# A change to a kernel

A Trainium2 kernel in raw Bass. Each change is traced through the code before it is run; then its result is given, and at the end why.

## The inputs

From the reference program:

~~~python
D_MODEL = 1024
BATCH = 1
SEQ = 512
DEPTH = 2
DEC_BATCH = 8
DEC_SEQ = 8
PAST_LEN = 512
PAGE_SIZE = 128
N_HEADS = 16
HEAD_DIM = D_MODEL // N_HEADS
N_A_LAYERS = DEPTH // 2
N_B_LAYERS = DEPTH - N_A_LAYERS
CONV_A_WIDTH = 31
FFN_CONV_WIDTH = 3
D_FF = ((8 * D_MODEL // 3 + 255) // 256) * 256
Q_BLOCK = 128
EPS = 1e-6
SB_BIAS_INIT = -7.0
kernel_name = 'yoco_conformer_stickbreak_decoder_step'
_drawn_inputs = setup_inputs
def setup_inputs(seed: int = 0) -> dict:
    key = jax.random.key(seed)
    ks = iter(jax.random.split(key, 40))
    def nrm(shape, scale):
        return jax.random.normal(next(ks), shape, jnp.float32) * scale
    def gain(shape):
        return 1.0 + nrm(shape, 0.05)
    n_pages = PAST_LEN // PAGE_SIZE
    n_used = DEC_BATCH * n_pages
    n_phys = n_used + n_used // 4
    page_table = jax.random.permutation(next(ks), n_phys)[:n_used].reshape(DEC_BATCH, n_pages).astype(jnp.int32)
    hd = N_HEADS * HEAD_DIM
    return {
        'x_prompt': nrm((BATCH, SEQ, D_MODEL), 1.0),
        'x_sample': nrm((DEC_BATCH, DEC_SEQ, D_MODEL), 1.0),
        'c_prompt': nrm((BATCH, D_MODEL), 1.0),
        'c_sample': nrm((DEC_BATCH, D_MODEL), 1.0),
        'state_conv_a': nrm((N_A_LAYERS, DEC_BATCH, CONV_A_WIDTH - 1, D_MODEL), 0.5),
        'state_ffn_conv': nrm((DEPTH, DEC_BATCH, FFN_CONV_WIDTH - 1, D_FF), 1.0),
        'cache_k': nrm((n_phys, PAGE_SIZE, N_HEADS, HEAD_DIM), 1.0),
        'cache_v': nrm((n_phys, PAGE_SIZE, N_HEADS, HEAD_DIM), 1.0),
        'page_table': page_table,
        'w_ada': nrm((DEPTH, D_MODEL, 6 * D_MODEL), D_MODEL ** -0.5),
        'b_ada': nrm((DEPTH, 6 * D_MODEL), 0.02),
        'g_pre_mix': gain((DEPTH, D_MODEL)),
        'g_post_mix': gain((DEPTH, D_MODEL)),
        'g_pre_ffn': gain((DEPTH, D_MODEL)),
        'g_post_ffn': gain((DEPTH, D_MODEL)),
        'w_a_in': nrm((N_A_LAYERS, D_MODEL, 2 * D_MODEL), D_MODEL ** -0.5),
        'w_a_dw': nrm((N_A_LAYERS, CONV_A_WIDTH, D_MODEL), CONV_A_WIDTH ** -0.5),
        'b_a_dw': nrm((N_A_LAYERS, D_MODEL), 0.02),
        'ln_a_g': gain((N_A_LAYERS, D_MODEL)),
        'ln_a_b': nrm((N_A_LAYERS, D_MODEL), 0.02),
        'w_a_out': nrm((N_A_LAYERS, D_MODEL, D_MODEL), D_MODEL ** -0.5),
        'g_kv': gain((D_MODEL,)),
        'w_kv': nrm((D_MODEL, 2 * hd), D_MODEL ** -0.5),
        'w_q': nrm((N_B_LAYERS, D_MODEL, hd), 0.5 * D_MODEL ** -0.5),
        'w_o': nrm((N_B_LAYERS, hd, D_MODEL), hd ** -0.5),
        'b_sb': SB_BIAS_INIT + nrm((N_B_LAYERS, N_HEADS), 0.1),
        'w_ffn_up': nrm((DEPTH, D_MODEL, 2 * D_FF), D_MODEL ** -0.5),
        'w_ffn_dw': nrm((DEPTH, FFN_CONV_WIDTH, D_FF), FFN_CONV_WIDTH ** -0.5),
        'b_ffn_dw': nrm((DEPTH, D_FF), 0.02),
        'w_ffn_down': nrm((DEPTH, D_FF, D_MODEL), D_FF ** -0.5),
    }
def setup_inputs(seed=0):
    import zlib
    import numpy as np
    out = dict(_drawn_inputs(seed))
    spreads = {}
    factors = {'ln_a_b': 3.499, 'b_ffn_dw': 5.696}
    for name, (base, spread) in spreads.items():
        noise = np.random.default_rng([zlib.crc32(name.encode()), seed]).standard_normal(out[name].shape)
        drawn = base * np.exp(spread * noise) if base else spread * noise
        out[name] = __import__('jax').numpy.asarray(drawn.astype(out[name].dtype))
    for name, factor in factors.items():
        out[name] = (out[name] * factor).astype(out[name].dtype)
    return out
~~~

## The kernel

This version passes the check below. Parts that the changes do not touch are left out, as marked.

~~~python
from collections import namedtuple
from contextlib import ExitStack
import numpy as np
import concourse.bass as bass
from concourse import mybir
F32 = mybir.dt.float32
F32R = mybir.dt.float32r
BF16 = mybir.dt.bfloat16
I32 = mybir.dt.int32
ALU = mybir.AluOpType
ACT = mybir.ActivationFunctionType
P = 128
D = 1024
C = D // P
TP = 512
NS, TS = 8, 8
TT = TP + NS * TS
HALF = TT // 2
# ... lines 19 to 21 left out
FF = 2816
FC = FF // P
FH = FC // 2
# ... lines 25 to 47 left out
PIECES = 2 * C
# ... lines 49 to 54 left out
X_LOADS = 4
RING = 3
# ... lines 57 to 79 left out
def _blocks_in_order():
# ... lines 81 to 93 left out
    up, down = list(range(C)), list(range(C))[::-1]
# ... lines 95 to 106 left out
FIRST, FINAL = {}, {}
for _b, _bl in enumerate(BLOCKS):
    FIRST.setdefault((_bl.phase, _bl.layer, _bl.half), _b)
    FINAL[_bl.phase, _bl.layer, _bl.half] = _b
V0, K1, Q0, Q1, O0 = (FIRST[k] for k in (("v", 0, None), ("k", 0, 1), ("q", 0, 0), ("q", 0, 1), ("o", 0, 0)))
UP0, UP1 = FIRST["up", 0, 0], FIRST["up", 1, 0]
V_EARLY = 4
# ... lines 114 to 116 left out
    at = {}
# ... lines 118 to 125 left out
        elif not kept and key not in held:
# ... lines 127 to 136 left out
LOAD, LOAD_FIRST, SLOT, PRIOR = _loads()
# ... lines 138 to 142 left out
SLOT[KEY_SLOT_LOAD] = C + 1
# ... lines 144 to 175 left out
NORM_STEPS = [(0, n, None) for n in FIRST_CHUNKS]
# ... lines 177 to 181 left out
STEP = {key: o for o, key in enumerate(NORM_STEPS)}
# ... lines 183 to 218 left out
        for out, at in ((made, k), (rounded, k - 1), (low, k - 2)):
# ... lines 220 to 222 left out
def query_steps(b):
    made, split = [], []
    for h, start in ((0, K1), (1, Q0)):
# ... lines 226 to 236 left out
def trunk_kernel(nc, x_in, c_in, par_in, b_sb_in, w_ada, w_k8, w_down, state_a, state_f,
                 cache_kt, cache_v, page_table, y_out, conv_a_p, conv_a_s, ffn_tails, k_out, v_out):
    with ExitStack() as ctx:
        cursor = [16512]
        def place(name, shape, dtype=F32, at=None):
            size = int(np.prod(shape[1:])) * (2 if dtype == BF16 else 4)
            size = (size + 31) // 32 * 32
            here = cursor[0] if at is None else at[0]
            if at is None:
                cursor[0] += size
            else:
                at[0] += size
                assert at[0] <= at[1], (name, at)
            return nc.alloc_sbuf_tensor_at(name, shape, dtype, offset=here)
# ... lines 251 to 254 left out
        def sem(name):
            return ctx.enter_context(nc.semaphore(name))
        x = place("x", [P, C, TT])
        raw_off = cursor[0]
        raw = [place(f"raw{s}", [P, FH * P]) for s in range(RING)]
        w_off = cursor[0]
        w_hi = [place(f"w_hi{s}", [P, FH * P], F32R) for s in range(RING)]
        w_lo = [place(f"w_lo{s}", [P, FH * P], F32R) for s in range(RING)]
        h_off = cursor[0]
        h_hi = place("h_hi", [P, C, TT], F32R)
        h_lo = place("h_lo", [P, C, TT], F32R)
# ... lines 266 to 276 left out
        ident = place("ident", [P, P], BF16)
        mask = place("mask", [P, P], BF16)
        mask_new = place("mask_new", [P, NS * TS], BF16)
        eps_col = place("eps_col", [P, 1])
        rs = place("rs", [P, TT])
        pages = place("pages", [1, NS * PAGES], I32)
        four_diag = place("four_diag", [P, ADA_TILES, NB])
        y_off = cursor[0]
        y = place("y", [P, C, TT])
        tri_at = [y_off, y_off + C * TT * 4]
        tri_f = place("tri_f", [P, P], at=tri_at)
        neg_ones_f = place("neg_ones_f", [P, P], at=tri_at)
        q_t = place("q_t", [P, PAIRS, TT], at=[y_off, y_off + C * TT * 4])
        wide = region(2 * FC * HALF * 4)
        at = wide()
        for n in range(RING, C + 1):
            w_hi.append(place(f"w_hi{n}", [P, C * P], F32R, at=at))
            w_lo.append(place(f"w_lo{n}", [P, C * P], F32R, at=at))
        act_hi = place("act_hi", [P, FC, HALF], F32R, at := wide())
        act_lo = place("act_lo", [P, FC, HALF], F32R, at)
        u_p = place("u_p", [P, C, WA - 1 + TP], at=(at := wide()))
        diag = place("diag", [P, DIAG_TILE, P], at=at)
        tap_sum = place("tap_sum", [P, TP], at=at)
        first_at = wide()
        ada_u = [place(f"ada_u{j}", [P, C * P], at=first_at) for j in range(6)]
        assert at[0] <= first_at[0]
        at[0] = first_at[0]
        u_s = place("u_s", [P, C, NS, WA - 1 + TS], at=at)
        ada_w = [place(f"ada_w{s}", [P, C * P], at=at) for s in range(ADA_RING)]
        last_at = [y_off + 2 * P * 4 * 2, y_off + C * TT * 4]
        ada_first = ada_w + ada_u
        ada_first += [place(f"ada_y{j}", [P, C * P], at=last_at) for j in range(4)]
        ada_first += [place(f"ada_s{j}", [P, C * P], at=[o, o + C * P * 4])
                      for j, o in enumerate((w_off + 2 * FH * P * 4, w_off + 5 * FH * P * 4))]
        ada_own = [place(f"ada_h{j}", [P, C * P], at=[h_off + j * C * P * 4, h_off + (j + 1) * C * P * 4])
                   for j in range(len(OWN_TILE))]
        ident_sum = place("ident_sum", [P, P], at=[h_off, h_off + P * P * 4])
# ... lines 314 to 319 stand in the diff
        att_from = at[0]
        temp = region(229368 // 32 * 32 - cursor[0])
        at = temp()
        y_sq = [place(f"y_sq{j}", [P, HALF], at=at) for j in range(2)]
        y_sum = [place(f"y_sum{h}", [P, HALF], at=at) for h in range(2)]
# ... lines 325 to 327 left out
        hn_s = place("hn_s", [P, C, NS * TS], at=at)
        shared = at[0] - temp()[0]
        s_prod = place("s_prod", [P, NS, TS, WA], at=temp())
        h_first = place("h_first", [P, 2, TP], at=temp())
        tap_prod = [place(f"tap_prod{j}", [P, TP], at=temp(NS * TS * WA * 4 + j * TP * 4)) for j in range(PRODS - 1)]
        c_raw = place("c_raw", [P, C, NB], at=temp())
        sq = place("sq", [P, 2, TT], at=temp(4 * HALF * 4))
        sig = place("sig", [P, TT], at=(at := temp(shared)))
        odd_taps = place("odd_taps", [P, TP], at=at)
        mod_t = place("mod_t", [P, 4 * P], at=at)
        c_act = place("c_act", [P, C, 32], at=at)
        tap_prod.append(place(f"tap_prod{PRODS - 1}", [P, TP], at=list(at)))
        sq_ln = [place("sq_ln0", [P, TT], at=temp(shared)), place("sq_ln1", [P, TT], at=at)]
# ... lines 341 to 346 stand in the diff
        ge = place("ge", [P, HALF], at=at)
        prod = place("prod", [P, HALF], at=at)
        tails = place("tails", [P, FC, (1 + NS) * 2], at=at)
        f_state = place("f_state", [P, FC, NS * 2], at=at)
        at = [att_from, temp()[1]]
# ... lines 352 to 359 left out
        sp_new = place("sp_new", [P, PAIRS, NS * TS], at=at)
        key_at = at[0]
        k_page = [place(f"k_page{t}", [P, PAIRS * PAGE], at=at) for t in range(2)]
        w_hi.append(place(f"w_hi{C + 1}", [P, C * P], F32R, at=[key_at, key_at + C * P * 4]))
        w_lo.append(place(f"w_lo{C + 1}", [P, C * P], F32R, at=[key_at + C * P * 4, key_at + 2 * C * P * 4]))
# ... lines 365 to 368 left out
        at = behind_raw(0)
        ident_f = place("ident_f", [P, P], at=at)
        att_st = place("att_st", [P, PAIRS, 2, TS], at=at)
        sp_st = place("sp_st", [P, PAIRS, 2, TS], at=at)
        o_seq = place("o_seq", [P, 2 * P], at=behind_raw(1))
        q_seq = place("q_seq", [P, PAIRS, 4 * TS], at=behind_raw(2))
        s_one, s_two = ((RING_SLOT[O_LOAD] + n) % RING for n in (1, 2))
        k_page += [place(f"k_page{2 + t}", [P, PAIRS * PAGE], at=ring_at(raw_off, (O_LOAD + 2 * t) % RING)) for t in range(2)]
        v_page = [place(f"v_page{t}", [P, D], at=ring_at(w_off, n))
                  for t, n in enumerate((s_one, s_two, RING + s_one, RING + s_two))]
        ps = ctx.enter_context(nc.psum_tensor("ps", [P, 8, 512], F32))
# ... lines 380 to 386 left out
        def seq(ap):
            return ap.rearrange("p (s t) -> p s t", s=NS)
        def seq_all(tile):
            return tile[:, :, TP:TT].rearrange("p c (s t) -> p c s t", s=NS)
        def by_seq(ap):
            return ap.unsqueeze(3).to_broadcast([P, C, NS, TS])
# ... lines 393 to 398 left out
        w_in = [sem(f"w_in{s}") for s in range(RING)]
        s_hi, s_lo, gemm_done = sem("w_hi_made"), sem("w_lo_made"), sem("block_multiplied")
# ... lines 401 to 420 left out
        hn_made, hn_seq, silu_made, h_hi_ready, h_ready = (
            sem(n) for n in ("hn_made", "hn_seq_step", "silu_made", "h_hi_ready", "h_ready"))
        taps, conv_seq, conv_centred, pads_ready = (
            sem(n) for n in ("taps_added", "seq_taps_added", "conv_centred", "pads_zeroed"))
        cv_tap, conv_done, gelu_done = sem("cv_tap"), sem("conv_done"), sem("gelu_done")
        edge_put, tail_saved = sem("gate_edge_put"), sem("tail_saved")
        prod_done, act_hi_done, act_ready = sem("prod_done"), sem("act_hi_done"), sem("act_ready")
# ... lines 428 to 434 stand in the diff
        z_done, exped, capped, lned, sp_done, suffixed, att_done, av_done = (
            sem(n) for n in ("z_done", "exp_done", "exp_capped", "ln_done", "softplus_done", "suffix_added",
                             "att_done", "av_done"))
        sp_hi_done, sp_lo_done = sem("softplus_hi"), sem("softplus_lo")
# ... lines 439 to 450 left out
        def v_bank(half, t):
            return ((6, 7, 0, 1, 2), (4, 5, 6, 7, 0))[half][t]
# ... lines 453 to 456 left out
        def gate_number(bl):
            return (2 * bl.layer + bl.half) * FC + bl.unit // 2
# ... lines 459 to 464 left out
        def _(sp):
            for j in range(X_LOADS):
                pair = slice(C // X_LOADS * j, C // X_LOADS * (j + 1))
                sp.dma_start(x[:, pair, :], x_in[:, pair, :]).then_inc(s_x[j], 16)
            def ada_piece(n):
# ... lines 470 to 472 left out
                if n in OWN_TILE or n in OWN_AGAIN:
# ... lines 474 to 477 left out
                    else:
                        sp.wait_ge(gemm_done, 2 * C)
# ... lines 480 to 484 left out
            def weights(n):
                bl = BLOCKS[LOAD_FIRST[n]]
                src = w_down if bl.phase == "down" else w_k8
                if n >= RING:
                    sp.wait_ge(s_lo, n - RING + 1)
                sp.dma_start(raw[n % RING][:, 0:bl.k * P], src[bl.row]).then_inc(w_in[n % RING], 16)
# ... lines 491 to 498 left out
            for b in range(2 * C):
# ... lines 500 to 502 left out
                weights(RING + b)
            for n in range(piece, OWN_AGAIN.stop):
                ada_piece(n)
            for n in range(RING + 2 * C, 2 * RING + 2 * C):
# ... lines 507 to 509 left out
            for n in range(2 * RING + 2 * C, O_LOAD + 2):
# ... lines 511 to 516 left out
            for i in range(1, NS):
# ... lines 518 to 520 left out
            sp.wait_ge(k_used, NS)
            for n in range(O_LOAD + 2, LOADS):
                weights(n)
            for c in (N_CHAINS - 2, N_CHAINS - 1):
                lo, hi = half_cols(CHAINS[c].half)
                for p in range(C // 2):
                    if c < N_CHAINS - 1:
                        sp.wait_ge(x_ready, c * (C // 2) + p + 1)
                    elif p < SUM_PAIRS:
# ... lines 530 to 535 left out
        def _(pe):
            flat = ps[:].rearrange("p b c -> p (b c)")
            def bank_wait(b):
                for kind, k, count in FREE[b]:
                    pe.wait_ge((pair_free if kind == "pair" else bank_free)[k], count)
            def norm_wait(norm, kb, h):
                pe.wait_ge(h_ready, STEP[norm, kb, h] + 1)
            def both_halves(b, kbs=range(C)):
                s = SLOT[LOAD[b]]
                if 0 in kbs:
                    pe.wait_ge(s_lo, LOAD[b] + 1)
# ... lines 547 to 553 left out
                if C - 1 in kbs:
                    mm.then_inc(gemm_done, 1)
            def one_half(b, ready=None, kbs=None):
                bl, s = BLOCKS[b], SLOT[LOAD[b]]
                lo, hi = half_cols(bl.half)
                down = bl.phase == "down"
                kbs = range(bl.k) if kbs is None else kbs
                if 0 in kbs:
                    pe.wait_ge(s_lo, LOAD[b] + 1)
# ... lines 563 to 574 left out
                if bl.k - 1 in kbs:
                    mm.then_inc(gemm_done, 1)
# ... lines 577 to 598 left out
            def ada_piece(n):
                kb, h = n % PIECES // 2, n % 2
# ... lines 601 to 665 left out
            for q in range(QUARTERS):
                pe.wait_ge(first_seq_low, q + 1)
                for kb in (q, q + C // 2):
                    norm_wait(0, kb, None)
# ... lines 670 to 701 left out
            def square_sum(h, p):
                pe.wait_ge(sq_ready, h * (C // 2) + p + 1)
                pair = two(sq_ln[p % 2][:])
                for j in range(2):
                    mm = pe.matmul(ps[:, 2 * STAT + h, 0:HALF], lhsT=mean_w[:], rhs=pair[:, j, :],
# ... lines 707 to 720 left out
            def next_block(b):
                bl = BLOCKS[b]
                ready = None
                if bl.phase in ("a_out", "k", "q") and bl.pos == 0:
                    ready = lambda kb: norm_wait(NORM_OF[bl.phase], kb, bl.half)
                elif bl.phase == "up" and bl.pos == 0:
                    ready = lambda kb: norm_wait(5 if bl.layer else 2, kb, bl.half)
                elif bl.phase == "down" and bl.pos == 0:
                    ready = lambda kb: pe.wait_ge(act_ready, (2 * bl.layer + bl.half) * FC + bl.part * FH + kb + 1)
                before = [c for c, ch in enumerate(CHAINS) if ch.norm in (2, 5) and not ch.half and b - ch.ended == ch.x_stat + 1]
# ... lines 731 to 737 left out
            for kb in range(C):
                norm_wait(1, kb, 0)
                for b in range(2 * C, 2 * C + RING):
                    one_half(b, kbs=(kb,))
                if kb % 2 == 0:
                    square_sum(1, kb // 2)
                else:
                    late_pieces(2)
            def up_pair(b):
                bl = BLOCKS[b]
                for kb in range(C):
                    norm_wait(5 if bl.layer else 2, kb, bl.half)
                    one_half(b, kbs=(kb,))
                    if kb == C - 1:
                        y_stat(4 * bl.layer + 1)
                    one_half(b + 1, kbs=(kb,))
                chain_stats(b)
                chain_stats(b + 1)
            for b in range(2 * C + RING, V0):
                if b in (UP0, UP0 + 1):
                    if b == UP0:
                        up_pair(b)
                    continue
                if b == 2 * C + 3:
                    turn_group(GROUPS - 2)
                elif b == 2 * C + 7:
# ... lines 764 to 767 left out
            def v_block(n, tiles):
                b = V0 + n
                pe.wait_ge(s_lo, LOAD[b] + 1)
                for j in range(2):
                    kb = 2 * (n % 4) + j
# ... lines 773 to 787 stand in the diff
                    x_stat(3)
            for b in range(V0 - 4, V0):
                pe.wait_ge(bank_free[BANK[b]], DRAINED[b])
            pe.wait_ge(rs_ready, STAT_AT[3, "x"] + 1)
            for n in range(V_EARLY):
# ... lines 793 to 804 stand in the diff
                if i > 0:
                    pe.wait_ge(att_done, 2 * i)
                for c in range(4):
                    at, n = chunk_cols(c)
                    for j in range(2):
                        r, b0 = slice(HD * j, HD * j + HD), 3 * j * 512
# ... lines 811 to 813 left out
                for j in range(2):
                    b0 = 3 * j * 512
                    for c in range(4):
                        at, n = chunk_cols(c)
                        mm = pe.matmul(flat[:, b0 + at:b0 + at + P], lhsT=ident[:], rhs=mask[:],
                                       start=False, stop=True, skip_group_check=True)
                    mm.then_inc(z_done, 1)
            def suffix_part(j, i, low):
                b0, part = 3 * j * 512, (sp_lo if low else sp_hi)[j]
                pe.wait_ge(sp_lo_done if low else sp_hi_done, 2 * i + (j + 1))
                for c in range(4):
                    at, n = chunk_cols(c)
                    pe.matmul(flat[:, b0 + at:b0 + at + n], lhsT=tri_r[:], rhs=part[:, at:at + n],
                              start=False, stop=True, skip_group_check=True)
                for c in range(3):
                    at = chunk_cols(c)[0]
                    for c2 in range(c + 1, 4):
                        at2, n2 = chunk_cols(c2)
                        mm = pe.matmul(flat[:, b0 + at + (c2 - c) * P:b0 + at + (c2 - c) * P + n2],
                                       lhsT=neg_ones_r[:], rhs=part[:, at2:at2 + n2],
# ... lines 834 to 836 left out
            def av_pair(i):
# ... lines 838 to 840 left out
                for c in range(4):
                    at, n = chunk_cols(c)
                    for j in range(2):
                        mm = pe.matmul(ps[HD * j:HD * j + HD, 6, c * P:TP],
                                       lhsT=v_n[:, c, i * P + HD * j:i * P + HD * j + HD],
# ... lines 846 to 868 left out
                pe.matmul(ps[:, 7, :], lhsT=tri_r[:].bitcast(F32), rhs=att_s[:], start=False, stop=True, skip_group_check=True)
                pe.wait_ge(seq_later, PAGES * (i + 1))
                mm = pe.matmul(ps[:, 7, :], lhsT=neg_ones_r[:].bitcast(F32), rhs=z_seq[:], start=False, stop=True,
                               skip_group_check=True)
                mm.then_inc(seq_suffixed, 1)
# ... lines 874 to 880 stand in the diff
                        pe.wait_ge(v_in[c], 16 * i + 16)
                    for j in range(4):
                        w = (att_s[:, c * P:(c + 1) * P] if c < PAGES else staged)[:, 32 * j:32 * j + 32]
                        v = (v_page[c] if c < PAGES else v_n[:, 4])[:, 256 * j:256 * j + 256]
# ... lines 885 to 887 left out
            def turn_output(i):
                pe.wait_ge(seq_o_copied, i + 1)
                columns = ident_f[:].rearrange("p (j a b) -> p j a b", a=2, b=2 * TS)
# ... lines 891 to 894 left out
            def new_scores():
                for b in (Q1 + C - 2, Q1 + C - 1):
                    pe.wait_ge(bank_free[BANK[b]], DRAINED[b])
                for p in range(PAIRS):
                    for j in range(2):
                        r = slice(HD * j, HD * j + HD)
                        mm = pe.matmul(ps[r, 7, p * 64:(p + 1) * 64], lhsT=k_t[r, p, TP:TT], rhs=q_t[r, p, TP:TT],
# ... lines 902 to 904 left out
                for j in range(2):
                    r = slice(HD * j, HD * j + HD)
# ... lines 907 to 909 left out
                for j in range(2):
                    r = slice(HD * j, HD * j + HD)
                    mm = pe.matmul(ps[r, 7, :], lhsT=ident[0:64, 0:64],
# ... lines 913 to 915 left out
            def new_suffix():
                pe.wait_ge(new_step, 6)
                for j in range(2):
                    r = slice(HD * j, HD * j + HD)
# ... lines 920 to 923 left out
            for n in range(C):
                next_block(Q1 + n)
                if n == 1:
                    pe.wait_ge(buffers_free, 1)
                    pe.wait_ge(v_act, 6)
                    pe.wait_ge(v_dve, 4)
# ... lines 930 to 932 left out
                elif n in (4, 5):
# ... lines 934 to 976 left out
            for b in range(O0 + 1, len(BLOCKS)):
                if b == O0 + C:
                    pe.wait_ge(seq_bank_free, NS)
# ... lines 980 to 994 left out
        def _(act):
# ... lines 996 to 1000 left out
            def split(n):
                s, cols = n % RING, BLOCKS[LOAD_FIRST[n]].k * P
                act.wait_ge(w_in[s], 16 * (n // RING) + 16)
# ... lines 1004 to 1010 left out
                if PRIOR[n] >= 0:
                    act.wait_ge(gemm_done, PRIOR[n] + 1)
                act.activation(w_hi[SLOT[n]][:, 0:cols], raw[s][:, 0:cols], ACT.Copy).then_inc(s_hi, 1)
# ... lines 1014 to 1017 left out
            def h_step(norm, n, h):
# ... lines 1019 to 1024 left out
                if norm == 4:
                    act.wait_ge(gemm_done, Q0 if h else K1)
                if n is None:
                    act.activation(h_hi[:, :, TP:TT], hn_s[:], ACT.Copy).then_inc(h_hi_ready, 1)
                    return
                lo, hi = half_cols(h) if norm == 3 else prompt_cols(h)
                if norm == 3:
                    act.activation(h_hi[:, n, lo:hi], hn[o % HN][:, 0:hi - lo], ACT.Copy).then_inc(h_hi_ready, 1)
# ... lines 1033 to 1041 left out
            def silu_hi(n, h):
# ... lines 1043 to 1045 left out
                act.activation(h_hi[:, n, lo:hi], hn[o % HN][:], ACT.Copy).then_inc(h_hi_ready, 1)
            def first_seq_round(q):
                act.wait_ge(first_seq_made, q + 1)
                act.activation(pair_of(h_hi, q)[:, :, TP:TT], pair_of(hn_s, q), ACT.Copy).then_inc(first_seq_hi, 1)
# ... lines 1050 to 1055 left out
            def copy_group(g):
                act.wait_ge(ada_done, PIECES * (g + 1))
                act.wait_ge(mod_turned, g)
                act.activation(mod_t[:], ps[:, 7 if g == GROUPS - 1 else 6, :], ACT.Copy).then_inc(mod_copied, 1)
# ... lines 1060 to 1103 left out
            for i in range(C):
                act.wait_ge(gemm_done, 2 * i + 1)
# ... lines 1106 to 1120 left out
                if i == C - 1:
                    act.wait_ge(gemm_done, 2 * C)
# ... lines 1123 to 1183 left out
            def chain_steps(b):
                for c, ch in enumerate(CHAINS):
# ... lines 1186 to 1188 left out
                    if ch.norm is None:
                        continue
# ... lines 1191 to 1200 left out
            def drain_y(b):
# ... lines 1202 to 1207 left out
                act.wait_ge(gemm_done, b + 1)
# ... lines 1209 to 1213 left out
                ins = act.activation(y[:, n, lo:hi], bank[:, 0:hi - lo], ACT.Copy, scale=g_mod[r % 2][:, n, 0:1])
                if bl.half:
                    ins = act.activation(y[:, n, TP:TT], bank[:, HP:HALF], ACT.Copy)
                ins.then_inc(bank_free[BANK[b]], 1)
            def drain_gate(b):
                bl, g = BLOCKS[b], gate_number(BLOCKS[b])
                f, bank = bl.layer * FC + bl.unit // 2, ps[:, BANK[b], 0:HALF]
                act.wait_ge(gemm_done, b + 1)
                if g >= 2:
                    act.wait_ge(conv_done, g - 1)
                    act.wait_ge(tail_saved, g - 1)
                if bl.half == 0:
                    act.activation(g_pad[g % 2][:, 2:2 + HALF], bank, ACT.Copy)
                else:
                    act.activation(g_pad[g % 2][:, 2:2 + HP], bank[:, 0:HP], ACT.Copy)
                    act.activation(g_seq[g % 2][:, :, 2:2 + TS], seq(bank[:, HP:HALF]), ACT.Copy)
# ... lines 1230 to 1233 left out
            def drain_value(b):
                g = gate_number(BLOCKS[b])
                act.wait_ge(gemm_done, b + 1)
                if g > 0:
                    act.wait_ge(prod_done, g)
                act.activation(val[:], ps[:, BANK[b], 0:HALF], ACT.Copy).then_inc(bank_free[BANK[b]], 1)
                act.wait_ge(conv_done, g + 1)
                act.activation(ge[:], cv[:], ACT.Gelu_apprx_tanh).then_inc(gelu_done, 1)
            def gated_hi(b):
                bl, g = BLOCKS[b], gate_number(BLOCKS[b])
                act.wait_ge(prod_done, g + 1)
                if bl.unit == 1 and bl.half + bl.layer:
                    act.wait_ge(gemm_done, LAST_DOWN[bl.layer, bl.half] + 1)
                if g == 0:
                    act.wait_ge(conv_stored, 32)
                if g == 2 * FC:
                    act.wait_ge(kv_stored, 48)
                act.activation(act_hi[:, bl.unit // 2, :], prod[:], ACT.Copy).then_inc(act_hi_done, 1)
            def after_block(b):
                bl = BLOCKS[b]
                if bl.phase in ("a_out", "o") or (bl.phase == "down" and bl.part == 1):
                    drain_y(b)
                elif bl.phase == "up" and bl.unit % 2 == 0:
                    drain_gate(b)
                elif bl.phase == "up":
                    drain_value(b)
                elif bl.phase == "k":
                    lo, hi = half_cols(bl.half)
                    act.wait_ge(gemm_done, b + 1)
                    act.activation(k_t[:, bl.unit, lo:hi], ps[:, BANK[b], 0:HALF], ACT.Copy).then_inc(bank_free[BANK[b]], 1)
                elif bl.phase == "v" and bl.unit % 4 == 3:
# ... lines 1265 to 1273 stand in the diff
                    act.activation(q_t[:, bl.unit, lo:hi], ps[:, BANK[b], 0:HALF], ACT.Copy, scale=HD ** -0.5)\
                        .then_inc(bank_free[BANK[b]], 1)
                for norm, n, h in query_steps(b)[1]:
                    h_step(norm, n, h)
# ... lines 1278 to 1293 left out
            def softplus_hi(j, i):
# ... lines 1295 to 1297 left out
                act.activation(sp_hi[j][:], att[j][:], ACT.Copy).then_inc(sp_hi_done, 1)
# ... lines 1299 to 1315 left out
            for n in range(C):
# ... lines 1317 to 1321 left out
                elif n == 2:
                    ln(0, 0)
                    ln(1, 0)
                elif n == 3:
                    softplus_hi(0, 0)
                    softplus_hi(1, 0)
                elif n > 4 and n < 7:
# ... lines 1329 to 1338 left out
            act.wait_ge(bias_row, 1)
# ... lines 1340 to 1365 left out
            act.wait_ge(k_used, NS)
            split(KEY_SLOT_LOAD)
            seq_weights(PAIRS - 1)
            act.wait_ge(seq_av, NS)
# ... lines 1370 to 1379 left out
        def _(dve):
# ... lines 1381 to 1406 left out
            def norm_make(norm, n, h):
# ... lines 1408 to 1424 left out
                if o >= HN:
                    dve.wait_ge(h_ready, o - HN + 1)
# ... lines 1427 to 1433 left out
            def norm_low(norm, n, h):
                o = STEP[norm, n, h]
                dve.wait_ge(h_hi_ready, o + 1)
                if n is None:
                    dve.tensor_tensor(h_lo[:, :, TP:TT], hn_s[:], h_hi[:, :, TP:TT].bitcast(F32), ALU.subtract)\
                        .then_inc(h_ready, 1)
# ... lines 1440 to 1442 left out
                if norm in (1, 3):
                    dve.tensor_tensor(out, src, high, ALU.subtract).then_inc(h_ready, 1)
                else:
                    layer, at = SHIFT[norm]
                    dve.scalar_tensor_tensor(out=out, in0=src, scalar=mod[:, layer, at + n, 0:1], in1=high,
                                             op0=ALU.add, op1=ALU.subtract).then_inc(h_ready, 1)
# ... lines 1449 to 1468 left out
            def first_make(n):
                q, o = n % (C // 2), STEP[0, n, None]
                if o >= 2:
                    dve.wait_ge(h_ready, o - 1)
# ... lines 1473 to 1475 left out
            def first_low(n):
                dve.wait_ge(h_hi_ready, STEP[0, n, None] + 1)
                dve.scalar_tensor_tensor(out=h_lo[:, n, 0:TP], in0=h_first[:, n // (C // 2), :], scalar=mod[:, 0, n, 0:1],
                                         in1=h_hi[:, n, 0:TP].bitcast(F32), op0=ALU.add, op1=ALU.subtract)\
                    .then_inc(h_ready, 1)
# ... lines 1481 to 1541 left out
            def glu(i):
                dve.wait_ge(pair_free[0], i + 1)
                dve.wait_ge(gemm_done, 2 * i + 2)
# ... lines 1545 to 1639 left out
            def chain_steps(b):
                for c, ch in enumerate(CHAINS):
# ... lines 1642 to 1647 left out
                    if ch.norm is None:
                        continue
# ... lines 1650 to 1665 left out
            def gate_conv(b):
                bl, g = BLOCKS[b], gate_number(BLOCKS[b])
                i = bl.unit // 2
                f = bl.layer * FC + i
# ... lines 1670 to 1672 left out
                for j in (1, 0):
                    w, signal = prm("w_ffn_dw", f * WF + j), cv_tap if j else conv_done
                    parts = [(cv[:, 0:np_], pad[:, j:j + np_])]
                    if bl.half:
                        parts.append((seq(cv[:, HP:HALF]), sq_pad[:, :, j:j + TS]))
# ... lines 1678 to 1690 left out
                dve.wait_ge(act_hi_done, g + 1)
                dve.tensor_tensor(act_lo[:, i, :], prod[:], act_hi[:, i, :].bitcast(F32), ALU.subtract)\
                    .then_inc(act_ready, 1)
            def v_half(hf):
# ... lines 1695 to 1702 stand in the diff
                    gate_conv(b)
                elif bl.phase == "up":
                    gated(b)
                elif bl.phase == "v" and bl.unit % 4 == 3:
# ... lines 1707 to 1718 left out
                elif b == 2 * C + 6:
                    bias_mod(GROUPS - 1)
                if b == V0:
# ... lines 1722 to 1748 left out
            def seq_o(i):
                dve.wait_ge(seq_o_turned, i + 1)
                for lo in range(2):
                    if lo:
                        dve.wait_ge(seq_hi_done, i + 1)
                    for j in range(2):
                        r = slice(HD * j, HD * j + HD)
                        src = ps[r, 7, 256:384].rearrange("p (a t h q) -> p t a h q", a=2, h=2, q=TS)[:, :, :, j]
                        hi, low = (h[r, :, TP + i * TS:TP + (i + 1) * TS].rearrange("p (t a) q -> p t a q", a=2)
                                   for h in (h_hi, h_lo))
# ... lines 1759 to 1763 left out
            def pair_o(i):
                dve.wait_ge(av_done, i + 1)
                dve.tensor_copy(h_hi[:, i, 0:TP], ps[:, 6, :]).then_inc(pair_hi_done, 1)
                dve.wait_ge(pair_hi_done, i + 1)
                dve.tensor_tensor(h_lo[:, i, 0:TP], ps[:, 6, :], h_hi[:, i, 0:TP].bitcast(F32), ALU.subtract)\
# ... lines 1769 to 1783 left out
            dve.tensor_reduce(out=bsb_row[:], in_=bsb_sel[:], axis=mybir.AxisListType.X, op=ALU.add).then_inc(bias_row, 1)
            for n in range(C):
                after_block(Q1 + n)
                for h in range(2):
                    if n == 1:
                        cap(h, 0)
                    elif n == 2:
                        softplus(h, 0)
                    elif n == 3:
# ... lines 1793 to 1823 left out
            dve.wait_ge(k_used, NS)
# ... lines 1825 to 1832 left out
        def _(pool):
# ... lines 1834 to 1838 left out
            pool.memset(ident[:], 1.0).then_inc(s_const, 1)
# ... lines 1840 to 1856 left out
            for n, (base, cm, pattern) in enumerate(((-1, -1, [[TS, NS], [1, TS]]), (0, 1, [[-TS, NS], [0, TS]]),
                                                     (TS - 1, -1, [[TS, NS], [0, TS]]))):
# ... lines 1859 to 1864 left out
            pool.tensor_tensor(hn_s[:], x[:, :, TP:TT], rs[:, TP:TT].unsqueeze(1).to_broadcast([P, C, TT - TP]),
                               ALU.mult).then_inc(first_seq, 1)
            for q in range(QUARTERS):
                t = pair_of(hn_s, q).rearrange("p c (s t) -> p c s t", s=NS)
                scale, shift = (pair_of(m, q)[:, :, 1:NB].unsqueeze(3).to_broadcast([P, 2, NS, TS])
# ... lines 1870 to 1876 left out
                pool.tensor_tensor(pair_of(h_lo, q)[:, :, TP:TT], pair_of(hn_s, q), pair_of(h_hi, q)[:, :, TP:TT].bitcast(F32),
# ... lines 1878 to 1882 left out
            def split_ahead(b):
                for n in NEXT_LOADS.get(b, ()):
                    s = SLOT[n]
                    pool.wait_ge(s_hi, n + 1)
                    pool.wait_ge(s_lo, n)
                    pool.tensor_tensor(w_lo[s][:, 0:C * P], raw[n % RING][:, 0:C * P], w_hi[s][:, 0:C * P].bitcast(F32),
# ... lines 1889 to 1912 left out
            pool.affine_select(out=bsb_sel[:], in_=bsb_sel[:], compare_op=ALU.is_ge, fill=0.0, base=0,
                               pattern=[[-TS, HEADS]], channel_multiplier=1).then_inc(s_const, 1)
            pool.wait_ge(s_const, 20)
            pool.affine_select(out=bsb_sel[:], in_=bsb_sel[:], compare_op=ALU.is_ge, fill=0.0, base=TS - 1,
                               pattern=[[TS, HEADS]], channel_multiplier=-1).then_inc(s_const, 1)
            def first_half(layer):
                g0 = 2 * layer * FC
# ... lines 1920 to 1923 left out
                for i in range(FC):
                    b = FIRST["up", layer, 0] + 2 * i
                    wait_drained(pool, b)
                    pool.tensor_copy(tails[:, i, 0:2], g_pad[(g0 + i) % 2][:, HALF:HALF + WF - 1]).then_inc(tail_saved, 1)
            def second_half(layer):
                g0 = (2 * layer + 1) * FC
# ... lines 1930 to 1935 left out
                def save_tail(i):
# ... lines 1937 to 1940 left out
                    pool.tensor_copy(tails[:, i, 2:].rearrange("p (s t) -> p s t", t=2), g_seq[j][:, :, TS:TS + 2])\
                        .then_inc(tail_saved, 1)
                pool.wait_ge(tail_saved, g0)
                pool.wait_ge(s_fstate, 16 * (layer + 1))
                put_edge(0)
                for i in range(FC):
                    if i + 1 < FC:
                        put_edge(i + 1)
                    save_tail(i)
                if layer == DEPTH - 1:
                    pool.wait_ge(gemm_done, FINAL["up", layer, 1] + 1)
                    pool.tensor_copy(ident_sum[:], ident[:]).then_inc(ident_ready, 1)
                pool.wait_ge(tail_saved, g0 + FC)
                pool.dma_start(ffn_tails[layer], tails[:]).then_inc(tails_stored, 16)
            pool.wait_ge(mod_ready, GROUPS)
# ... lines 1956 to 1964 stand in the diff
                wait_drained(pool, b)
            pool.dma_start(k_out, k_t[:]).then_inc(kv_stored, 16)
            pool.wait_ge(tails_stored, 16)
            pool.wait_ge(h_ready, STEP[4, C - 1, 1] + 1)
            pool.tensor_copy(ident_f[:], ident[:]).then_inc(buffers_free, 1)
# ... lines 1970 to 1975 left out
            def stage_q(i):
                for j in range(2):
                    r = slice(HD * j, HD * j + HD)
                    for a in range(2):
                        at = 2 * TS * a + TS * j
                        pool.tensor_copy(q_seq[r, a:PAIRS:2, at:at + TS], q_t[r, a:PAIRS:2, TP + i * TS:TP + (i + 1) * TS])\
                            .then_inc(q_staged, 1)
            def stage_new(dst, src, i):
                for j in range(2):
                    r = slice(HD * j, HD * j + HD)
                    pool.tensor_copy(dst[r, :, j, :], src[r, :, i * TS:(i + 1) * TS]).then_inc(new_staged, 1)
# ... lines 1987 to 1989 left out
            pool.wait_ge(gemm_done, O0)
# ... lines 1991 to 1996 left out
            for i in range(1, NS):
# ... lines 1998 to 2006 left out
            pool.wait_ge(seq_o_turned, NS)
            pool.wait_ge(gemm_done, O0 + C + 2)
# ... lines 2009 to 2014 left out
_OUTS = [("y_t", (P, C, TT)), ("conv_a_p", (P, C, WA - 1)), ("conv_a_s", (P, C, NS, WA - 1 + TS)),
         ("ffn_tails", (DEPTH, P, FC, 2 * NB)), ("k_t", (P, PAIRS, TT)), ("v", (TT, D))]
# ... lines 2017 to 2021 left out
def kernel(**inputs):
# ... lines 2023 to 2025 left out
    tokens = np.concatenate([v["x_prompt"].reshape(TP, D), v["x_sample"].reshape(NS * TS, D)])
# ... lines 2027 to 2037 left out
    def up(layer, hf):
        w, n = v["w_ffn_up"][layer], FH * P
        return alternate(w[:, hf * n:(hf + 1) * n], w[:, FF + hf * n:FF + (hf + 1) * n])
# ... lines 2041 to 2046 left out
    w_down = np.concatenate([_blocks(v["w_ffn_down"][layer][hf * FH * P:(hf + 1) * FH * P], FH, P)
                             for layer in range(DEPTH) for hf in range(2)])
# ... lines 2049 to 2051 left out
    arrays = {
# ... lines 2053 to 2059 left out
        "state_a": np.pad(_features(v["state_conv_a"][0]).transpose(0, 3, 1, 2), ((0, 0), (0, 0), (0, 0), (0, TS))),
        "state_f": _features(v["state_ffn_conv"]).transpose(1, 0, 4, 2, 3).reshape(DEPTH, P, FC, NS * (WF - 1)),
# ... lines 2062 to 2083 left out
~~~

## The check

Each version is built for the chip and then run in the instruction-level simulator with its race detector on. The run must end, and the outputs must be finite and agree with the reference within bounds. A version can fail by a data race, a semaphore race, a deadlock, NaN or inf, wrong values, a read of memory that it has not written, or a refusal by the build. The simulator fills memory that was never written with NaN and refuses most reads of bytes that still belong to an earlier tile.

## Change 1, to the kernel above

~~~diff
--- before.py
+++ after.py
@@ -314,6 +314,7 @@
         ada_again = [place(f"ada_g{j}", [P, C * P], at=[h_off + o, h_off + o + C * P * 4])
                      for j, (o, _) in enumerate(AGAIN_AT)]
         diag_more = place("diag_more", [P, PE_TAPS[-1] - DIAG_TILE, P], at=[h_off + 7 * C * P * 4, h_off + 9 * C * P * 4])
+        two_eyes = place("two_eyes", [P, P], at=wide((C + 1 - RING) * 2 * C * P * 4))
         k_t = place("k_t", [P, PAIRS, TT], at=(at := wide()))
         v_n = place("v_n", [P, 5, D], at=at)
         att_new = place("att_new", [P, PAIRS, NS * TS], at=at)
@@ -341,6 +342,8 @@
         x_first = place("x_first", [P, TT], at=temp(shared))
         g_pad = [place(f"g_pad{j}", [P, WF - 1 + HALF], at=(at if j else (at := temp(shared)))) for j in range(2)]
         g_seq = [place(f"g_seq{j}", [P, NS, WF - 1 + TS], at=at) for j in range(2)]
+        v_part = place("v_part", [P, 512], at=temp(shared))
+        h_dec = place("h_dec", [P, C, 2 * NS * TS], F32R, at=list(at))
         x_sq_spare = place("x_sq_spare", [P, 2, HALF], at=list(at))
         cv = place("cv", [P, HALF], at=at)
         val = place("val", [P, HALF], at=at)
@@ -428,7 +431,9 @@
         v_act, v_dve = sem("v_read_act"), sem("v_read_dve")
         conv_stored, tails_stored, kv_stored, x_stored = (
             sem(n) for n in ("conv_stored", "tails_stored", "kv_stored", "x_stored"))
-        bias_row, v_doubled = sem("bias_row_summed"), sem("v_new_doubled")
+        bias_row, eyes_made = sem("bias_row_summed"), sem("two_identities_made")
+        dec_joined = sem("decode_parts_joined")
+        v_summed, v_new = sem("v_new_halves_summed"), sem("v_new_copied")
         buffers_free, new_step = sem("attention_buffers_free"), sem("new_step")
         k_in, v_in = ([sem(f"{n}_page_in{s}") for s in range(PAGES)] for n in "kv")
         k_used, q_staged, new_staged = (sem(n) for n in ("k_pages_used", "q_seq_staged", "att_new_staged"))
@@ -773,15 +778,29 @@
                     if n < 4 and 4 in tiles:
                         norm_wait(3, kb, 1)
                     for t in tiles:
-                        m = P if t < 4 else TT - 4 * P
-                        if n == 4 and j == 0 and t in (2, 3, 4):
-                            pe.wait_ge(v_dve if t == 3 else v_act, 2 if t == 4 else 1)
+                        if t == 4:
+                            continue
+                        if n == 4 and j == 0 and t in (2, 3):
+                            pe.wait_ge(v_dve if t == 3 else v_act, 1)
                         for q, (a, w) in enumerate(((h_hi, w_hi), (h_lo, w_hi), (h_hi, w_lo))):
-                            mm = pe.matmul(ps[0:m, v_bank(n // 4, t), :], lhsT=a[:, kb, t * P:t * P + m],
+                            mm = pe.matmul(ps[:, v_bank(n // 4, t), :], lhsT=a[:, kb, t * P:t * P + P],
                                            rhs=w[SLOT[LOAD[b]]][:, j * 512:(j + 1) * 512],
                                            start=(kb == 0 and q == 0), stop=(kb == C - 1 and q == 2))
                 if 4 in tiles:
+                    if n == 4:
+                        pe.wait_ge(v_act, 2)
+                    pe.wait_ge(dec_joined, 2 * (n % 4) + 2)
+                    for j in range(2):
+                        for q, w in enumerate((w_hi, w_lo)):
+                            mm = pe.matmul(ps[:, v_bank(n // 4, 4), :], lhsT=h_dec[:, 2 * (n % 4) + j, :],
+                                           rhs=w[SLOT[LOAD[b]]][:, j * 512:(j + 1) * 512],
+                                           start=(n % 4 + j + q == 0), stop=(n % 4 == 3 and j == 1 and q == 1))
                     mm.then_inc(gemm_done, 1)
+            def sum_new_values(hf):
+                pe.wait_ge(eyes_made, 4)
+                pe.wait_ge(v_act, 3 * hf + 3)
+                pe.matmul(ps[:, v_bank(hf, 4), :], lhsT=two_eyes[:], rhs=v_part[:], start=True, stop=True)\
+                    .then_inc(v_summed, 1)
             for n in range(V_EARLY):
                 v_block(n, (0, 1))
                 if n == 0:
@@ -793,12 +812,16 @@
                 v_block(n, (2, 3, 4))
             for n in range(V_EARLY, C):
                 v_block(n, range(5))
-            pe.wait_ge(v_act, 3)
+                if n == V_EARLY:
+                    sum_new_values(0)
+            pe.wait_ge(v_new, 1)
             pe.wait_ge(v_dve, 2)
             for b in range(K1, Q1):
                 if b == Q0:
-                    pe.wait_ge(v_act, 6)
+                    pe.wait_ge(v_new, 2)
                 next_block(b)
+                if b == K1 + 1:
+                    sum_new_values(1)
             def chunk_cols(c):
                 return ((0, 512), (512, 384), (1024, 256), (896, 128))[c]
             def z_pair(i):
@@ -874,7 +897,7 @@
             def seq_output(i):
                 pe.wait_ge(seq_att, i + 1)
                 pe.wait_ge(new_staged, 4 * i + 4)
-                pe.wait_ge(v_doubled, 16)
+                pe.wait_ge(v_new, 2)
                 staged = att_st[:].rearrange("p a j q -> p (a j q)")
                 for c in range(PAGES + 1):
                     if c < PAGES:
@@ -1265,9 +1288,12 @@
                     hf = bl.unit // 4
                     act.wait_ge(gemm_done, b + 1)
                     for t in (0, 2, 4):
-                        m = P if t < 4 else TT - 4 * P
-                        act.activation(v_n[0:m, t, hf * 512:(hf + 1) * 512], ps[0:m, v_bank(hf, t), :], ACT.Copy)\
-                            .then_inc(v_act, 1)
+                        if t == 4 and hf:
+                            act.wait_ge(v_summed, 1)
+                        elif t == 4:
+                            act.wait_ge(tail_saved, 2 * FC)
+                        act.activation(v_part[:] if t == 4 else v_n[:, t, hf * 512:(hf + 1) * 512],
+                                       ps[:, v_bank(hf, t), :], ACT.Copy).then_inc(v_act, 1)
                 elif bl.phase == "q":
                     lo, hi = half_cols(bl.half)
                     act.wait_ge(gemm_done, b + 1)
@@ -1695,8 +1721,13 @@
                 dve.wait_ge(gemm_done, V0 + 4 * hf + 4)
                 for t in (1, 3):
                     dve.tensor_copy(v_n[:, t, hf * 512:(hf + 1) * 512], ps[:, v_bank(hf, t), :]).then_inc(v_dve, 1)
+            def new_values(hf):
+                dve.wait_ge(v_summed, hf + 1)
+                dve.tensor_copy(v_n[:, 4, hf * 512:(hf + 1) * 512], ps[:, v_bank(hf, 4), :]).then_inc(v_new, 1)
             def after_block(b):
                 bl = BLOCKS[b]
+                if b in (V0 + V_EARLY + 1, K1 + 2):
+                    new_values(int(b > K1))
                 if bl.phase in ("a_out", "o") or (bl.phase == "down" and bl.part == 1):
                     drain_y(b)
                 elif bl.phase == "up" and bl.unit % 2 == 0:
@@ -1956,9 +1987,20 @@
             pool.dma_start(f_state[:], state_f[0]).then_inc(s_fstate, 16)
             first_half(0)
             second_half(0)
-            pool.wait_ge(v_act, 6)
+            pool.wait_ge(gemm_done, FINAL["down", 0, 1] + 1)
+            for j in range(2):
+                r = slice(64 * j, 64 * j + 64)
+                for a in range(2):
+                    pool.tensor_copy(two_eyes[r, 64 * a:64 * a + 64], ident[r, r]).then_inc(eyes_made, 1)
+            pool.wait_ge(eyes_made, 4)
+            for g in range(C // 2):
+                pair = slice(2 * g, 2 * g + 2)
+                pool.wait_ge(h_ready, STEP[3, 2 * g + 1, 1] + 1)
+                for j, part in enumerate((h_hi, h_lo)):
+                    pool.tensor_copy(h_dec[:, pair, 64 * j:64 * j + 64], part[:, pair, TP:TT]).then_inc(dec_joined, 1)
+            pool.wait_ge(v_act, 5)
             pool.wait_ge(v_dve, 4)
-            pool.dma_start(v_n[64:P, 4, :], v_n[0:64, 4, :]).then_inc(v_doubled, 16)
+            pool.wait_ge(v_new, 2)
             pool.dma_start(v_out[0:TP].rearrange("(t p) c -> p t c", p=P), v_n[:, 0:4, :]).then_inc(kv_stored, 16)
             pool.dma_start(v_out[TP:TT], v_n[0:TT - TP, 4, :]).then_inc(kv_stored, 16)
             for b in (Q0 - 2, Q0 - 1):
~~~

### Trace

1. The diff, hunk by hunk.
- Hunk 1: `two_eyes` [128,128] fp32 in `wide` at offset 6·8192 = 49152 bytes.
- Hunk 2: `v_part` [128,512] at `temp(shared)`; `h_dec` [128,8,128] F32R at `list(at)`, the start of `cv`.
- Hunk 3: `v_doubled` leaves; `eyes_made`, `dec_joined`, `v_summed`, `v_new` arrive.
- Hunk 4: PE tile 4 uses `h_dec` in 2 matmuls per chunk; new `sum_new_values`.
- Hunk 5: PE waits on `v_act` 3 and 6 become `v_new` 1 and 2; `sum_new_values` is called at n = 4 and after K1+1.
- Hunk 6: `seq_output` waits on `v_new` 2.
- Hunk 7: ACT copies tile 4 to `v_part`, with waits on `tail_saved` and `v_summed`.
- Hunk 8: DVE `new_values` copies banks 2 and 0 to `v_n[:, 4]`.
- Hunk 9: Pool builds `two_eyes` and `h_dec`; the doubling DMA leaves.

2. Values. `h_dec` columns 0:64 hold hi, columns 64:128 hold lo. Bank rows 0:64 become hi·(w_hi+w_lo) and rows 64:128 become lo·(w_hi+w_lo). `two_eyes[k, m]` is 1 where k mod 64 = m mod 64, so output row m is the sum of rows m mod 64 and 64 + m mod 64, on both halves of the partitions. That reproduces the doubled layout and adds only the small lo·lo term. `start=(n % 4 + j + q == 0)` holds once per group, at n = 0 and n = 4. Pool writes every `two_eyes` quarter (`ident` [64,64] bf16 into fp32) and every `h_dec` column: 4 and 8 copies, each on the partitions it reads.

3. Placement of `two_eyes`. Does 49152..49664 overlap live data? The weight slots 3..8 take 6·(4096+4096) = 49152 bytes, so it starts just behind them. `wide` is 2·22·288·4 = 50688 bytes, so it fits. `k_t` takes 8·576·4 = 18432 and `v_n` 20480, ending at 38912. `act_lo` spans 25344..50688, and byte 49152 is offset 23808, in chunks 20 and 21. The last readers are the down matmuls, and `pool.wait_ge(gemm_done, FINAL["down", 0, 1] + 1)` precedes the write. The later attention buffers (lines 352 to 359) are left out. The layer-1 rewrite of `act_lo` sits behind `act.wait_ge(kv_stored, 48)`, which follows `v_new` 2 and so both sum matmuls.

4. `v_part` over `g_pad`. It spans 2048 bytes from `shared`; `g_pad0` is 290·4 = 1160, padded to 1184, so `v_part` covers `g_pad0` and 864 bytes of `g_pad1`. Pool reads of the pads are closed by `act.wait_ge(tail_saved, 2 * FC)`: 22 from `first_half`, 22 from `second_half`, 44 in all. DVE conv reads are closed by `act.wait_ge(conv_done, g + 1)` in `drain_value` for g = 43. `put_edge` precedes `save_tail` on Pool for each i; its body is left out. `x_first` and `sq_ln0` at the same address belong to the first phase.

5. `h_dec` over `cv`, `val`, `ge`, `prod`. Each of those is 1152 bytes; 4096 bytes end inside `prod` (3456..4608), short of `tails`, whose DMA is in flight. The gating buffers were consumed before `act_ready`, which the down blocks wait for, and Pool waits for the last down block. `x_sq_spare` [128,2,288] shares the same first 2304 bytes. Is it still read when Pool writes `h_dec`? Its users are left out. Pool's first write follows `h_ready` at `STEP[3, 1, 1] + 1`, a step of norm 3 half 1, and PE orders `x_stat(3)` and `rs_ready` for chain 3 in the same stretch. The printed lines put the write after the half-1 norm has begun.

6. `h_dec` sources. Pool reads `h_hi`/`h_lo[:, 2g:2g+2, 512:576]` after `h_ready` ≥ `STEP[3, 2g+1, 1] + 1`. For norm 3, `lo, hi = half_cols(h)` includes the decode columns; DVE's `norm_low` waits on `h_hi_ready` before incrementing. The next writer of those columns, `h_step` with norm 4 and half 1, waits `gemm_done` ≥ Q0, past K1 = V0+8, which needs PE's `dec_joined` ≥ 8 at n = 3. PE waits `dec_joined` 2, 4, 6, 8 for n = 0..3 and the same, already met, for n = 4..7. The increments come from one engine, two per g.

7. Banks, half 0: tiles map to 6, 7, 0, 1, 2. ACT reads 6, 0, 2 (`v_act` 1, 2, 3); DVE reads 7, 1 (`v_dve` 1, 2). At n = 4, half 1 uses 4, 5, 6, 7, 0: tile 2 waits `v_act` 1, tile 3 `v_dve` 1, tile 4 `v_act` 2. `sum_new_values(0)` overwrites bank 2 after `v_act` ≥ 3, which also publishes `v_part`. Bank 2 holds no open group. DVE reads bank 2 after `v_summed` 1, and PE's `v_new` 1 keeps the blocks from K1 on off it until then.

8. Banks, half 1. ACT rewrites `v_part` after `v_summed` 1, closing the PE read. `sum_new_values(1)` waits `v_act` ≥ 6 and overwrites bank 0, read by ACT's sixth copy. Could k blocks use bank 0 meanwhile? Before the change PE ran K1..Q0−1 with only `v_act` 3, so those blocks likely do not write bank 0. `BANK` is left out. At Q0, `v_new` 2 implies `v_summed` 2, hence `v_act` 6, so the removed wait is subsumed. The removed `v_act` 3 is subsumed through `v_new` 1.

9. `gemm_done` still gets one increment per block with tile 4, on the last matmul; the Trainium skill (TensorE: Matmul & The Clock Gate) states that matmuls complete in program order, so it covers tiles 0 to 3.

10. Deadlock? DVE's `new_values(0)` sits at block V0+5, after `v_half(0)` at V0+3; PE issues the sum after block V0+4, needing ACT's drain of V0+3. That drain needs `gemm_done` V0+4 and `tail_saved` 44, both earlier. ACT's `split` calls for blocks up to V0+4 need only earlier blocks. `new_values(1)` at K1+2 blocks DVE until PE passes K1+1 and ACT drains V0+7; the norm-4 steps at K1 and K1+1 come before it. Pool's new chain needs the last down block and norm 3 half 1; `second_half(0)` ends at `tail_saved` 44, earlier. `split_ahead` placement on Pool is left out. No cycle appears in the printed lines.

11. Output DMAs. Pool waits `v_act` 5 (tiles 0 and 2 of half 1), `v_dve` 4 and `v_new` 2, covering all of `v_n`. `kv_stored` still totals 48. The `v_n[:, 4, 0:512]` write over weight slot 7 now comes from DVE at half-0 time, the same bytes that ACT wrote on partitions 0:64 at that time, reached through `v_act` 3. Partitions 64:128 of `v_n[:, 4, 0:512]` (bytes 34816..36864, slot 7 `w_hi`) are now written earlier than the old DMA; partitions 0:64 of those bytes were already written then, and a weight slot spans all partitions, so the slot is dead.

12. Legality. Three net semaphores are added against the 256 on the core, of which some are reserved. Pool touches SBUF only. The Pool copy is F32R to F32R; the Trainium skill does not say it is refused. The sum matmul has fp32 operands on both sides and 512 columns, one bank.

13. Weighing. No fault follows from the printed lines. The riskiest new accesses are Pool's `h_dec` write over `x_sq_spare` and `cv`, closed by the `gemm_done` and `h_ready` waits, and the bank-0 overwrite, closed by `pe.wait_ge(v_act, 3 * hf + 3)`. The version is expected to pass, with a race on an unprinted user or a refusal of the F32R copy as the residual risks.

Verdict before the run: it passes the check (chance of passing: 66 in 100).

### Result

The version passed the check. It also gave the right result on a Trainium2 chip.

## Why change 1 passed

A near version failed with a data race:

~~~text
RaceCondition: Serialization hazard (Pool instruction with Q7 core 0 reading SBUF partitions 64-79 then Pool instruction with Q7 core 4 reading SBUF partitions 64-79): the earlier instruction is Pool instruction #244 and engine Pool is only synchronized with Pool instructions through #239 when the current instruction issues; two Q7 cores both reading, or both writing, the same 16 SBUF partitions at the same time can corrupt data and hang the Pool engine (seen on trn2 hardware). Make the Pool engine wait for the earlier instruction's completion before it issues the current one.
Earlier instruction:
[cut]
~~~

From that version to this one:

~~~diff
--- before.py
+++ after.py
@@ -1993,4 +1993,5 @@
                 for a in range(2):
                     pool.tensor_copy(two_eyes[r, 64 * a:64 * a + 64], ident[r, r]).then_inc(eyes_made, 1)
+            pool.wait_ge(eyes_made, 4)
             for g in range(C // 2):
                 pair = slice(2 * g, 2 * g + 2)
~~~

The weak spot is the Pool sequence in the last hunk: four `two_eyes` copies, then the `h_dec` copies. For j = 1 the copies read `ident[r, r]` with `r = slice(64, 128)`. A Pool compute instruction counts its Q7 cores from the operand's start partition, so core 0 serves partitions 64-79 there. The first `h_dec` copy reads `part[:, pair, TP:TT]` from partition 0, where core 4 serves 64-79.

The near version's message names exactly this: core 0 then core 4 reading partitions 64-79, with the earlier instruction #244 while Pool was synchronized only through #239. The earlier one is likely a j = 1 `two_eyes` copy and the current one likely the first `h_dec` copy; the message does not name the pair.

The rule comes from the message: two cores must not read the same 16 partitions at once, even of different tensors. The Trainium skill (GPSIMD Engine Reference) adds that consecutive Pool instructions are no barrier between cores.

`pool.wait_ge(eyes_made, 4)` makes Pool wait until all four copies have completed. The `h_ready` wait that follows counts DVE work and says nothing about Pool's own copies. The `two_eyes` copies need no wait among themselves: equal starts use the same cores, and the two halves touch disjoint partitions.

The trace in hindsight. The trace reached the pass without the real risk. Step 2 noted "each on the partitions it reads" but never compared the core maps of start 64 and start 0. No step mentions `pool.wait_ge(eyes_made, 4)` on Pool, and step 13 ranked the `h_dec` overlay and bank 0 as riskiest. Steps 3, 4, 5, 8 and 10 rested partly on left-out lines (attention buffers, `put_edge`, users of `x_sq_spare`, `BANK`, `split_ahead`), and step 11 inferred the dead slot from the earlier kernel. The result settles both residual doubts: the build accepted the F32R Pool copy, and the race detector found no unordered user of `x_sq_spare`.

To carry over. When a change places Pool compute instructions with different start partitions next to each other (here 64 and 0) and their partitions overlap, check that Pool waits on the earlier ones' completion semaphore in between, even if both only read and the tensors differ.
